# A change to a kernel

A Trainium2 kernel in raw Bass. Each change is traced through the code before it is run; then its result is given, and at the end why.

## The inputs

From the reference program:

~~~python
D_MODEL = 1024
BATCH = 1
SEQ = 256
DEPTH = 2
CHUNK = 64
Q_BLOCK = 128
N_A_LAYERS = DEPTH // 2
N_B_LAYERS = DEPTH - N_A_LAYERS
RWKV_HEAD = 64
RWKV_HEADS = D_MODEL // RWKV_HEAD
DECAY_LORA = 64
ICLR_LORA = 64
GATE_LORA = 160
LNX_EPS = 64e-5
MLA_HEADS = 16
QK_NOPE = 64
QK_ROPE = 32
V_HEAD = 64
Q_LORA = 384
KV_LORA = 256
ROPE_THETA = 10000.0
NEG_INF = -1e30
D_FF = 2816
CONV_W = 3
NORM_EPS = 1e-6
DEPTH_2 = 1
GRID_W = 64
HEAD_DIM = 64
N_Q_HEADS = 8
N_KV_HEADS = 2
Q_PER_KV = N_Q_HEADS // N_KV_HEADS
ATTN_WIDTH = N_Q_HEADS * HEAD_DIM
KV_WIDTH = N_KV_HEADS * HEAD_DIM
AXIAL_DIM = HEAD_DIM // 2
SSD_D_INNER = D_MODEL
SSD_HEADDIM = 64
SSD_HEADS = SSD_D_INNER // SSD_HEADDIM
SSD_GROUPS = 2
SSD_HEADS_PER_GROUP = SSD_HEADS // SSD_GROUPS
SSD_STATE = 128
CONV_K = 5
CHUNK_2 = 128
CONV_CH = SSD_D_INNER + 2 * SSD_GROUPS * SSD_STATE
N_BRANCH = 2
D_FF_2 = ((8 * D_MODEL // 3 + 255) // 256) * 256
EPS = 1e-6
D_IN_PROJ = sum(IN_SPLITS)
def setup_inputs(seed=0):
    out = dict(first_inputs(seed))
    for name, value in second_inputs(seed + 1).items():
        if name != "x":
            out[name + "_2"] = value
    return out
def setup_inputs(seed=0):
    import zlib
    import numpy as np
    out = dict(_drawn_inputs(seed))
    spreads = {}
    factors = {'ffn_conv_b': 5.386,
     'a_w1': 7.915,
     'a_w2': 8.0,
     'q_norm_2': 8.0,
     'k_norm_2': 8.0,
     'conv_b_2': 4.352,
     'd_skip_2': 2.769,
     'norm2_post_2': 2.875,
     'ssd_norm_2': 2.872}
    for name, (base, spread) in spreads.items():
        noise = np.random.default_rng([zlib.crc32(name.encode()), seed]).standard_normal(out[name].shape)
        drawn = base * np.exp(spread * noise) if base else spread * noise
        out[name] = __import__('jax').numpy.asarray(drawn.astype(out[name].dtype))
    for name, factor in factors.items():
        out[name] = (out[name] * factor).astype(out[name].dtype)
    return out
~~~

## The kernel

This version passes the check below. Parts that the changes do not touch are left out, as marked.

~~~python
from contextlib import ExitStack
import numpy as np
import concourse.bass as bass
from concourse import mybir
F32 = mybir.dt.float32
F32R = mybir.dt.float32r
ALU = mybir.AluOpType
ACT = mybir.ActivationFunctionType
AX = mybir.AxisListType.X
P = 128
T = 256
NT = T // P
D = 1024
DC = D // P
HALF = 512
F = 2816
FC = F // P
H = 16
# ... lines 19 to 21 left out
QK = NOPE + ROPE
# ... lines 23 to 33 left out
NEG = -1e30
RING = 4
EARLY = 2
SLOT = 2048
# ... lines 38 to 49 left out
for _name, _n, _dmas in PLAN:
    FIRST[_name] = len(LANDED)
    for _ in range(_n):
# ... lines 53 to 55 left out
        SLOT_WIDTH.append(WIDTH.get(_name, SLOT))
# ... lines 57 to 68 left out
for _q, _tile in enumerate(ROW_TILES):
# ... lines 70 to 74 left out
def constants():
    s, t = np.arange(P)[:, None], np.arange(P)[None, :]
    tok = np.arange(T, dtype=np.float32)
    inv = (1.0 / (10000.0 ** (np.arange(0, ROPE, 2, dtype=np.float32) / ROPE))).astype(np.float32)
    ang = tok[:, None] * inv[None, :]
    c, sn = np.cos(ang), np.sin(ang)
    perm = np.zeros((P, P))
    cosT, sinT = np.zeros((P, T)), np.zeros((P, T))
    half = ROPE // 2
    for lo in range(0, P, ROPE):
        for i in range(half):
            perm[lo + half + i, lo + i] = 1
            perm[lo + i, lo + half + i] = 1
            cosT[lo + i] = cosT[lo + half + i] = c[:, i]
            sinT[lo + i], sinT[lo + half + i] = -sn[:, i], sn[:, i]
    kmask, qmask = np.zeros((P, T)), np.zeros((P, T))
# ... lines 91 to 96 stand in the diff
    axial = lambda a: a.reshape(NT, P, 32).transpose(1, 0, 2).reshape(P, -1)
    return {
        "ident": s == t, "after": s > t, "upto": s <= t, "before": s < t, "from": s >= t,
        "ones": np.ones((P, P)),
        "head_of": s // N == np.arange(2)[None, :], "perm": perm, "cosT": cosT, "sinT": sinT,
# ... lines 102 to 107 stand in the diff
for _k, _v in CONSTANTS.items():
    CONST_AT[_k] = _at
    _at += _v.shape[1]
CONST_W = _at
CONST_SB = CONST_AT["kmask"]
def build(nc, A, const_dram, out):
    with ExitStack() as ctx:
        def sb(name, shape, dtype=F32, stack=ctx):
            return stack.enter_context(nc.sbuf_tensor(name, shape, dtype))
        def sem(name):
            return ctx.enter_context(nc.semaphore(name))
# ... lines 119 to 128 stand in the diff
        stat = sb("stat", [P, 704])
        bank = [ctx.enter_context(nc.psum_tensor(f"bank{i}", [P, HALF], F32)) for i in range(8)]
        stat_used = [0]
# ... lines 132 to 135 left out
        def const(name, lo=0, hi=None):
            w = CONSTANTS[name].shape[1]
            return cst[:, CONST_AT[name] + lo:CONST_AT[name] + (w if hi is None else hi)]
        def col(name, i):
            return cols[:, COL[name] + i:COL[name] + i + 1]
        def bufs(i, n, mem=arena):
            tensor = [m for m, (first, count) in zip(mem, ARENA) if first <= i < first + count][0]
            at = [i - first for first, count in ARENA if first <= i < first + count][0]
            return tensor[:, at:at + n, :].rearrange("p b s -> p (b s)")
        def buf(i, lo=0, hi=SLOT, mem=arena):
            return bufs(i, 1, mem)[:, lo:hi]
# ... lines 147 to 152 left out
        def spread(ap, shape):
            return ap.broadcast_to(shape)
        ident = const("ident")
        po_ss, po_var, po_rstd, pr_ss, pr_var, pr_rstd = (small(n) for n in (4, 2, 2, 4, 2, 2))
        minus_half = small(32)
        landed = [sem(f"landed{r}") for r in range(RING)]
        slot_done = sem("slot_done")
        hi_ready, split_ready = sem("hi_ready"), sem("split_ready")
        x_landed = [sem("x_landed0"), sem("x_landed1")]
        const_landed, rows_landed = sem("const_landed"), sem("rows_landed")
        cols_turned, cols_ready, consts_set = sem("cols_turned"), sem("cols_ready"), sem("consts_set")
        side_landed = sem("side_landed")
        gpost_landed, gpre_landed, kv_landed = (sem(n) for n in ("gpost_landed", "gpre_landed", "kv_landed"))
        x_updated, out_stored = sem("x_updated"), sem("out_stored")
        dve_step = sem("dve_step")
        rows_done, post_mul, post_ss, post_var, post_rstd, pre_ss, pre_var, pre_rstd, xn_ready = (
            sem(n) for n in ("rows_done", "post_mul", "post_ss", "post_var", "post_rstd", "pre_ss", "pre_var", "pre_rstd",
                             "xn_ready"))
        squared, var_ready, rstd_ready = (sem(n) for n in ("squared", "var_ready", "rstd_ready"))
        turned, turn_a, turn_v = sem("turned"), sem("turn_a"), sem("turn_v")
        conv_step, act_done, ffn_prod, ffn_hi, ffn_done = (
            sem(n) for n in ("conv_step", "ffn_act_done", "ffn_prod", "ffn_hi", "ffn_done"))
# ... lines 175 to 179 left out
        EARLY_HI = {FIRST[name] + s: i for name, at in HI_OF.items() for s, i in enumerate(at)}
# ... lines 181 to 206 left out
        def wide2(pe, first, nslots, act2, base, before=None, told=None, between=None, second=None):
# ... lines 208 to 228 left out
        def wide_rows(pe, first, order, act2, base, ahead_of, rows=None, told=None):
# ... lines 230 to 252 left out
        def turn_pe(src, base, a, ready=None):
# ... lines 254 to 276 left out
        def split_act(act, n, rounds_on=0):
            r, w = n % RING, SLOT_WIDTH[n]
            act.wait_ge(landed[r], LANDED[n] + rounds_on * 32)
            nc.scalar.activation(buf(hi_of(n), 0, w, arena12), ring[:, r, 0:w], ACT.Copy).then_inc(hi_ready, 1)
        def split_lo(eng, on, n, rounds_on=0):
            r, w = n % RING, SLOT_WIDTH[n]
            eng.wait_ge(hi_ready, SPLIT_NO[n] + 1 + rounds_on * RING)
            on.tensor_tensor(ring12[:, r, 0:w], ring[:, r, 0:w], buf(hi_of(n), 0, w, arena12).bitcast(F32),
                             ALU.subtract).then_inc(split_ready, 1)
# ... lines 286 to 311 left out
        def turn_dve(dve, turn, a, base, hi, lo=None, parts=(0, 1)):
            for q in parts:
                src = bank[base + 2 * a + q][:, :].rearrange("p (c t) -> p c t", t=P)
                at = (slice(None), slice(4 * q, 4 * q + 4), slice(a * P, (a + 1) * P))
                dve.wait_ge(turn_a, half_turns(turn, a) * 2 + q + 1)
                nc.vector.tensor_tensor(chan(lo, arena12)[at], src, chan(hi, arena12)[at].bitcast(F32),
                                        ALU.subtract).then_inc(turn_v, 1)
# ... lines 319 to 395 left out
        def x_scaled(dve, i, a, dst=XN):
# ... lines 397 to 419 left out
        def gained_lo(dve, name, s, hi, raw, lo, chunks=range(4)):
# ... lines 421 to 426 left out
        def downs_hi(act):
            act.wait_ge(nd_landed, DOWN_LANDED)
            act.wait_ge(ffn_done, FC)
            for i, (name, s) in enumerate(DOWN_SIDE):
                gained_hi(act, name, s, buf(DOWN_HI[i], mem=arena12), buf(DOWN_RAW[i])).then_inc(xs_hi, 1)
        def downs_lo(dve):
            for i, (name, s) in enumerate(DOWN_SIDE):
                dve.wait_ge(xs_hi, DOWN_SPLIT0 + i + 1)
                gained_lo(dve, name, s, buf(DOWN_HI[i], mem=arena12), buf(DOWN_RAW[i]), buf(DOWN_RAW[i], mem=arena12)).then_inc(xs_split, 1)
        def latent_front_act(act):
# ... lines 437 to 443 left out
            gained_hi(act, "q_down", 1, buf(hi_of(n), mem=arena12), ring[:, n % RING, :]).then_inc(hi_ready, 1)
# ... lines 445 to 555 left out
        def early_hi(act, f, p):
            act.wait_ge((side_landed, nd_landed)[p], EARLY_LANDED[f][p])
            nc.scalar.activation(buf(EARLY_HI_AT[f][p], mem=arena12), buf(EARLY_RAW[f][p]), ACT.Copy).then_inc(xs_hi, 1)
        def early_lo(dve, f, p):
            dve.wait_ge(xs_hi, EARLY_SPLIT0[f] + p + 1)
            raw = EARLY_RAW[f][p]
            nc.vector.tensor_tensor(buf(raw, mem=arena12), buf(raw), buf(EARLY_HI_AT[f][p], mem=arena12).bitcast(F32),
                                    ALU.subtract).then_inc(xs_split, 1)
        def ffn_pe(pe, f, i, turn):
            first = FIRST[f"ffn_in{f}"]
# ... lines 566 to 591 left out
            def tile(it, j):
                r = (first + j) % RING
                pe.wait_ge(split_ready, SPLIT_NO[first + j] + 1 + it * RING)
# ... lines 595 to 605 left out
            def rows(k, a, halves=(0, 1)):
# ... lines 607 to 633 left out
        def ffn_act(act, f):
            first = FIRST[f"ffn_in{f}"]
            def tile(it, j):
# ... lines 637 to 640 left out
                else:
                    act.wait_ge(slot_done, first + it * RING + (j + 1))
# ... lines 643 to 652 left out
        def ffn_dve(dve, f):
            first = FIRST[f"ffn_in{f}"]
# ... lines 655 to 659 left out
            def tile(it, j):
                gate, up = bank[seat(j)][:, 0:T], bank[seat(j)][:, T:2 * T]
                conv = conv_acc[seat(j)]
                if f < 2:
                    dve.wait_ge(slot_done, first + it * RING + (j + 1))
# ... lines 665 to 706 left out
        ROWS, ROWS_LATE = 15, 11
        rows = [buf(ROWS, 0, P)] + [buf(ROWS_LATE, D + q * P, D + (q + 1) * P) for q in range(3)]
# ... lines 709 to 1123 left out
        def rwkv_act(act):
# ... lines 1125 to 1197 left out
            for l in range(PAIR_BANKS):
# ... lines 1199 to 1201 left out
                a, first = l // 8, bank_heads(l)[0]
                src = bank[4 + l % 4][:, :].rearrange("p (h x t) -> p h x t", x=2, t=P)
# ... lines 1204 to 1230 left out
            for l in range(PAIR_BANKS):
                a, first = l // 8, bank_heads(l)[0]
# ... lines 1233 to 1235 left out
                src = bank[4 + l % 4][:, :].rearrange("p (h x t) -> p h x t", x=2, t=P)
# ... lines 1237 to 1251 left out
            for g in range(6):
                act.wait_ge(u_mm, before_sweep(SWEEPS + 1) + g + 1)
                if g < 2:
                    dst, src = u0[:, g * HALF:(g + 1) * HALF], bank[g][:, :]
                else:
                    dst = sides(W_U1)[:, :, 4 * (g - 2):4 * (g - 1), :]
                    src = bank[g][:, :].rearrange("p (h x n) -> p x h n", x=2, n=N)
# ... lines 1259 to 1287 left out
        def rwkv_dve(dve):
# ... lines 1289 to 1363 left out
            for l in range(PAIR_BANKS):
                a, first = l // 8, bank_heads(l)[0]
                src = bank[4 + l % 4][:, :].rearrange("p (h x t) -> p h x t", x=2, t=P)
# ... lines 1367 to 1386 left out
                nc.vector.tensor_tensor(m, m, spread(const("upto").unsqueeze(1), [P, H, P]), ALU.mult)
            for l in range(PAIR_BANKS):
                a, first = l // 8, bank_heads(l)[0]
                src = bank[4 + l % 4][:, :].rearrange("p (h x t) -> p h x t", x=2, t=P)
# ... lines 1391 to 1430 left out
                nc.vector.tensor_tensor(heads(W_RK[a]), heads(W_RK[a]), spread(const("upto").unsqueeze(1), [P, H, P]),
                                        ALU.mult).then_inc(rk_masked, 1)
# ... lines 1433 to 1500 left out
        def rwkv_pool(pool):
# ... lines 1502 to 1520 left out
            pool.dma_start(buf(W_LNX, 0, D), A["a_lnx_w"][0].partition_broadcast(P)).then_inc(lnx_landed, 16)
            pool.dma_start(buf(W_LNX, D, 2 * D), A["a_lnx_b"][0].partition_broadcast(P)).then_inc(lnx_landed, 16)
            pool.wait_ge(y_saved, 16)
            pool.wait_ge(solved, 2)
            nc.gpsimd.memset(buf(W_U0, D, 2 * D), 0.0).then_inc(s1_zeroed, 1)
# ... lines 1526 to 1570 left out
        QM = QK + NT
# ... lines 1572 to 1576 left out
        (lat_ready, lat_turned, lat_hi, lat_in, krope_in, nope_evac, vh_evac, q_evac, perm_mm, kv_mm, q_odd, q_roped, s_mm, sm_max,
         sm_exp, p_ready, pt_mm, pt_evac, pv_mm, q_cos) = (
            sem(n) for n in ("lat_ready", "lat_turned", "lat_hi", "lat_in", "krope_in", "nope_evac", "vh_evac",
# ... lines 1580 to 1595 left out
        def mla_pe(pe):
# ... lines 1597 to 1682 left out
            def swapped(s):
# ... lines 1684 to 1688 left out
                nc.tensor.matmul(bank[PERM_BANK[s]][:, T:2 * T], const("perm"), q_raw[s % 2], start=True, stop=True).then_inc(perm_mm, 1)
            v = toks(M_V)
            def scores(h):
                if h == 0:
# ... lines 1693 to 1695 left out
                    pe.wait_ge(kv_landed, 32)
# ... lines 1697 to 1781 left out
        def mla_act(act):
# ... lines 1783 to 1799 left out
            def kv_weights_hi(s):
# ... lines 1801 to 1805 left out
                nc.scalar.activation(buf(KV_W_HI[s], mem=arena12), buf(KV_W[s]), ACT.Copy).then_inc(xs_hi, 1)
# ... lines 1807 to 1890 left out
        def mla_dve(dve):
# ... lines 1892 to 1900 left out
            def latents_lo(a, n):
                for c in LAT_C[n]:
                    dve.wait_ge(lat_hi, 5 * a + LAT_C[n][-1] + 1)
                    nc.vector.scalar_tensor_tensor(lat[1][lat_cells(c, a)], lat_bank(c, a), lat_gain(c),
                                                   lat[0][lat_cells(c, a)].bitcast(F32), ALU.mult, ALU.subtract).then_inc(lat_in, 1)
# ... lines 1906 to 1915 left out
            def kv_weights_lo(s):
                kv_half_lo(s, 0, SLOT).then_inc(xs_split, 1)
# ... lines 1918 to 1930 left out
            kv_half_lo(0, SLOT // 2, SLOT).then_inc(xs_split, 1)
# ... lines 1932 to 1974 left out
            def normalized(q):
# ... lines 1976 to 1980 left out
                for a in range(NT):
                    nc.vector.tensor_tensor(toks(M_O)[:, a, q * HALF:(q + 1) * HALF].rearrange("p (h n) -> p h n", n=N),
                                            bank[O_BANK[q][a]][:, :].rearrange("p (h n) -> p h n", n=N),
                                            spread(inverse[:, :, a:a + 1], [P, 8, N]), ALU.mult).then_inc(o_ready, 1)
            def o_lo(q):
                for a in range(NT):
                    dve.wait_ge(o_in, 4 + 2 * q + a + 1)
                    at = (slice(None), slice(4 * q, 4 * q + 4), slice(a * P, (a + 1) * P))
                    nc.vector.tensor_tensor(chan(M_OT_LO, arena12)[at],
                                            bank[(4, 0)[q] + a][:, :].rearrange("p (c t) -> p c t", t=P),
                                            chan(M_OT, arena12)[at].bitcast(F32), ALU.subtract).then_inc(o_split, 1)
# ... lines 1992 to 2027 left out
        def mla_pool(pool):
            for i, at in enumerate((slice(0, 2), slice(2, 3), slice(3, 4))):
# ... lines 2030 to 2032 left out
            for dst, name in ((kT, "kmask"), (qT, "qmask")):
# ... lines 2034 to 2036 left out
                src = const_dram[QK:QM, CONST_AT[name]:CONST_AT[name] + T]
                pool.dma_start(dst[QK:QM, :, :], src.unsqueeze(1).broadcast_to([NT, H, T])).then_inc(kv_landed, 16)
            for s in range(4):
# ... lines 2040 to 2042 left out
                nc.gpsimd.tensor_tensor(q_cosed[s % 2], q_raw[s % 2], const("cosT"), ALU.mult).then_inc(q_cos, 1)
        B_H, B_XC, B_XS, B_Z, B_GA, B_GS, B_QK, B_QR, B_QT, B_P, B_OT = 0, 1, 3, 4, 5, 6, 7, 8, 9, 10, 12
        B_H_LO, B_OT_LO, B_SQ_LO, B_T2_LO = 11, 9, 1, 9
        B_XF, B_XB, B_LHS, B_CARRY, B_GP, B_E, B_Y, B_SQ = 1, 2, 7, 8, 17, 11, 0, 2
# ... lines 2047 to 2051 left out
        qr = buf(B_QR, 0, NT * HD).rearrange("p (a n) -> p a n", a=NT)
        rot_tmp = [buf(B_QR, NT * HD + i * HD // 2, NT * HD + (i + 1) * HD // 2) for i in range(2)]
        qgT = buf(B_QT, 0, GJ * T).rearrange("p (j t) -> p j t", t=T)
        kgT = buf(B_QT, GJ * T, (GJ + 1) * T)
# ... lines 2056 to 2066 stand in the diff
        d_skip = arena_small[:, 512:512 + H]
        q_gain, k_gain = (arena_small[:, 768 + i * N:768 + (i + 1) * N] for i in range(2))
        qk_ss, qk_var, qk_rstd = (arena_small[:, 540 + 20 * i:560 + 20 * i] for i in range(3))
        g_max, g_nmax, g_sum, g_inv = (arena_small[:, 600 + 16 * i:616 + 16 * i] for i in range(4))
        carry_decay = arena_small[:, 700:700 + 4 * H]
        carry_x = [buf(B_CARRY, d * D, (d + 1) * D) for d in range(2)]
        yg_gain = buf(B_P, 0, D)
        yg_ss, yg_var, yg_rstd = (arena_small[:, 670 + 2 * i:672 + 2 * i] for i in range(3))
        (kv_evac, dt_read, conv2_done, xc_done, qg_evac, z_evac, gate_evac, dt_neg, dt_exp, dt_ln, a_exp,
         adt_ready, qk_roped, qk_turned, qk_in, cb_mm, cb_in, xs_turned, xs_in, xd_f_ready, xd_b_ready) = (
# ... lines 2077 to 2085 stand in the diff
        def q_weights_hi(act):
            act.wait_ge(nd_landed, Q_LANDED)
            act.wait_ge(ffn_done, 2 * FC)
            for s in range(2):
                nc.scalar.activation(buf(Q_HI[s], mem=arena12), buf(Q_RAW[s]), ACT.Copy).then_inc(xs_hi, 1)
        def q_weights_lo(dve):
            for s in range(2):
                dve.wait_ge(xs_hi, Q_SPLIT0 + s + 1)
                nc.vector.tensor_tensor(buf(Q_RAW[s], mem=arena12), buf(Q_RAW[s]), buf(Q_HI[s], mem=arena12).bitcast(F32),
                                        ALU.subtract).then_inc(xs_split, 1)
        def block_pe(pe):
# ... lines 2097 to 2099 left out
            def query(a, chunks):
                for k in chunks:
# ... lines 2102 to 2104 left out
                    w = [buf(at[s], mem=arena12)[:, kk * HALF:(kk + 1) * HALF] for at in (Q_HI, Q_RAW)]
# ... lines 2106 to 2154 left out
            wide2(pe, FIRST["z"], 4, h2, 0, told=first_rows, between=tokens_turned, second=6)
            pe.wait_ge(qk_roped, NT)
# ... lines 2157 to 2163 left out
            pe.wait_ge(adt_ready, 1)
            keep_busy(pe, 4, 3, 3 * P)
            for i, (mask, cells) in enumerate((("after", adt[:, 0, 0:H]), ("upto", adt[:, 1, 0:H]),
# ... lines 2167 to 2172 stand in the diff
                    pe.wait_ge(sm_exp, H + i - 1)
                for a in range(NT):
                    mm = nc.tensor.matmul(bank[g][:, a * T:(a + 1) * T], qgT[g * N:(g + 1) * N, j, a * P:(a + 1) * P],
# ... lines 2176 to 2184 left out
                                                 gp_buf[i % 3][:, a * T + b * P:a * T + (b + 1) * P], ident)
                mm.then_inc(pt_mm, 1)
            def values(i):
# ... lines 2188 to 2194 stand in the diff
                    mm = nc.tensor.matmul(bank[3][g * N:(g + 1) * N, (j % 2) * T:(j % 2 + 1) * T],
                                          vg[:, b, g * N:(g + 1) * N], gpt_buf[i % 2][:, b * T:(b + 1) * T],
# ... lines 2197 to 2202 stand in the diff
                    turn_p(k - 1)
                if k >= 2:
                    values(k - 2)
# ... lines 2206 to 2212 left out
            wide2(pe, FIRST["gates"], 4, h2, 4, before=first_gate, between=attention_step)
            wide2(pe, FIRST["gates"] + 4, 4, h2, 4, between=second_gate)
            attention_step(GH)
# ... lines 2216 to 2230 stand in the diff
            xf, xb = toks(B_XF), toks(B_XB)
            def mix_tokens(h):
                pe.wait_ge(m_ready, h + 1)
                hv = slice(h * N, (h + 1) * N)
                for a in range(NT):
                    for i, xd in enumerate((xf, xb)):
                        mm = by_columns(bank[4 + 2 * a + h // 8][:, (h % 8) * N:(h % 8 + 1) * N],
                                        e_buf[h % E_BUFS][:, (2 * i + a) * P:(2 * i + a + 1) * P], xd[:, a, hv], i == 0, i == 1)
                mm.then_inc(ssd_mm, 1)
            def carry(d):
                pe.wait_ge(carried, d + 1)
                if d == 0:
                    pe.wait_ge(o_split, 8 + 2)
                else:
                    pe.wait_ge(off_scaled, 2)
                for g in range(2):
                    nc.tensor.matmul(bank[2 + g][:, :], cb[g][:, 4 + d, :], carry_x[d][:, g * HALF:(g + 1) * HALF],
                                     start=True, stop=True).then_inc(off_mm, 1)
# ... lines 2249 to 2260 left out
            pe.wait_ge(e_ready, H)
            pe.wait_ge(off_scaled, 4)
            def y_turn(a):
                pe.wait_ge(yn_ready, a + 1)
# ... lines 2265 to 2285 left out
            pe.wait_ge(off_scaled, 4)
            wide_rows(pe, FIRST["attn_proj"], ((0, 0), (0, 1), (1, 0), (1, 1)), chan2(B_OT, B_OT_LO), 0, attention_rows,
                  told=attn_rows)
            wide_rows(pe, FIRST["ssd_proj"], PAIRS_ORDER, chan2(B_SQ, B_SQ_LO), 4, ssd_rows, told=first_rows)
            wide_rows(pe, FIRST["w_out"], HALVES_ORDER, chan2(B_T2, B_T2_LO), 4, out_rows, rows=4)
        def block_act(act):
# ... lines 2292 to 2323 left out
            act.wait_ge(first_rows, 1)
# ... lines 2325 to 2328 left out
            act.wait_ge(carry_mm, 1)
            nc.scalar.activation(carry_decay, bank[3][:, 0:4 * H], ACT.Exp).then_inc(carry_ready, 1)
            def exps(i):
                act.wait_ge(sm_max, H + i + 1)
                if i >= 3:
                    act.wait_ge(pt_mm, H + i - 2)
                for a in range(NT):
                    op = nc.scalar.activation(gp_buf[i % 3][:, a * T:(a + 1) * T], bank[i % GKV][:, a * T:(a + 1) * T], ACT.Exp,
# ... lines 2337 to 2342 stand in the diff
                    act.wait_ge(pv_mm, H + i - 1)
                nc.scalar.activation(gpt_buf[i % 2], bank[2][:, :], ACT.Copy).then_inc(pt_evac, 1)
            def first_gate():
# ... lines 2346 to 2351 left out
            def outputs(b):
                act.wait_ge(pv_mm, H + 4 * (b + 1))
                nc.scalar.activation(buf(B_OT, b * HALF, (b + 1) * HALF, arena12), bank[3][:, :], ACT.Copy).then_inc(o_in, 1)
            for k in range(GH):
# ... lines 2356 to 2361 stand in the diff
                    outputs(0)
                ahead(act, FIRST["gates"] + k + 2, split_act)
            evac(GH - 1)
            for h in range(H):
# ... lines 2366 to 2369 left out
                act.wait_ge(seg_mm, h + 1)
                if h >= E_BUFS:
                    act.wait_ge(ssd_mm, h - E_BUFS + 1)
                nc.scalar.activation(e_buf[h % E_BUFS], bank[h % 2][:, :], ACT.Exp).then_inc(e_ready, 1)
            second_gate()
            for a in range(NT):
                act.wait_ge(yz_ready, a + 1)
# ... lines 2377 to 2389 left out
        def block_dve(dve):
# ... lines 2391 to 2402 left out
            for a in range(NT):
                op = nc.vector.scalar_tensor_tensor(adt[:, a, :], a_log[:, 0, :], -1.0, dt[:, a, :], ALU.mult, ALU.mult)
# ... lines 2405 to 2409 left out
            for c in range(XC):
# ... lines 2411 to 2416 left out
                for j in (0, 1, 3, 4):
                    shift = j - 2
                    dst = slice(max(0, -shift), T - max(0, shift))
                    src = slice(max(0, shift), T - max(0, -shift))
# ... lines 2421 to 2428 left out
            for g in range(2):
# ... lines 2430 to 2434 left out
                nc.vector.tensor_copy(cb[g][:, 4:6, :], blocks[:, 1:3, :]).then_inc(cb_in, 1)
# ... lines 2436 to 2438 left out
            for gain, lo, n in ((q_gain, 0, GH), (k_gain, GH, GKV)):
                cells = qk[:, :, lo * N:(lo + n) * N].rearrange("p a (h n) -> p a h n", n=N)
                op = nc.vector.tensor_tensor(cells, cells, spread(gain.unsqueeze(1).unsqueeze(1), [P, NT, n, N]), ALU.mult)
            link(dve, op)
            for a in range(NT):
                src = qk[:, a, :].rearrange("p (h r n) -> p h r n", r=2, n=32)
                dst = qr[:, a, :].rearrange("p (h r n) -> p h r n", r=2, n=32)
                t0, t1 = (x.rearrange("p (h r n) -> p h r n", r=2, n=16) for x in rot_tmp)
                cos, sin = (spread(const(n, a * 32, (a + 1) * 32).rearrange("p (r n) -> p r n", r=2).unsqueeze(1),
                                   [P, nh, 2, 16]) for n in ("acos", "asin"))
                x1, x2 = src[:, :, :, 0:16], src[:, :, :, 16:32]
                for lo, f1, f2, op in ((0, cos, sin, ALU.subtract), (16, sin, cos, ALU.add)):
# ... lines 2451 to 2455 left out
                last.then_inc(qk_roped, 1)
                dve.wait_ge(qk_roped, a + 1)
# ... lines 2458 to 2461 left out
            nc.vector.tensor_copy(buf(B_QT, 0, HALF), bank[0][:, :]).then_inc(qk_in, 1)
            nc.vector.tensor_copy(buf(B_QT, HALF, 2 * HALF), bank[1][:, :]).then_inc(qk_in, 1)
# ... lines 2464 to 2478 left out
            def outputs(b):
                dve.wait_ge(o_in, 8 + b + 1)
                at = slice(b * HALF, (b + 1) * HALF)
                nc.vector.tensor_tensor(buf(B_OT_LO, mem=arena12)[:, at], bank[3][:, :], buf(B_OT, mem=arena12)[:, at].bitcast(F32),
                                        ALU.subtract).then_inc(o_split, 1)
            by_head = lambda ap: ap.rearrange("p a (h n) -> p a h n", n=N)
            xs, xf, xb = (by_head(toks(m)) for m in (B_XS, B_XF, B_XB))
            def sources(k):
                if k == 1:
                    dve.wait_ge(xs_in, 4)
                    nc.vector.tensor_tensor(xf, xs, spread(dt[:, :, 0:H].unsqueeze(3), [P, NT, H, N]), ALU.mult).then_inc(xd_f_ready, 1)
                elif k == 2:
                    dve.wait_ge(cb_in, 2)
                    nc.vector.tensor_tensor(xb, xs, spread(dt[:, :, H:2 * H].unsqueeze(3), [P, NT, H, N]), ALU.mult).then_inc(xd_b_ready, 1)
                elif k == 3:
                    dve.wait_ge(xd_b_ready, 1)
                    nc.vector.tensor_tensor(xs, xs, spread(d_skip.unsqueeze(1).unsqueeze(3), [P, NT, H, N]), ALU.mult).then_inc(dx_ready, 1)
                elif k == 4:
                    dve.wait_ge(carry_ready, 1)
                    for d, xd in enumerate((xf[:, 0], xb[:, 1])):
# ... lines 2499 to 2511 stand in the diff
                if k == 5:
# ... lines 2513 to 2520 stand in the diff
                                        ALU.mult).then_inc(m_ready, 1)
            def off_diagonal(d, g):
                dve.wait_ge(off_mm, 2 * d + g + 1)
                decay = carry_decay[:, (2 * d + 1) * H + 8 * g:(2 * d + 1) * H + 8 * (g + 1)]
                nc.vector.tensor_tensor(carry_x[d][:, g * HALF:(g + 1) * HALF].rearrange("p (h n) -> p h n", n=N),
                                        bank[2 + g][:, :].rearrange("p (h n) -> p h n", n=N),
                                        spread(decay.unsqueeze(2), [P, 8, N]), ALU.mult).then_inc(off_scaled, 1)
            def carried_on(d, g):
                dve.wait_ge(off_scaled, 2 * d + g + 1)
# ... lines 2530 to 2532 left out
                if g == 1:
                    op.then_inc(dx_ready, 1)
            def second_gate():
                after_slots(dve, "gates", 8)
                for j in range(4):
# ... lines 2538 to 2545 stand in the diff
                if h in (4, 5):
                    off_diagonal(0, h - 4)
                if h in (6, 7):
# ... lines 2549 to 2556 left out
            dve.wait_ge(ssd_mm, H)
            dve.wait_ge(dx_ready, 1 + NT)
# ... lines 2559 to 2570 left out
            def mixed(a):
                if a == 0:
                    dve.wait_ge(gate_evac, 9)
                    dve.wait_ge(first_rows, 2)
# ... lines 2575 to 2581 left out
            for a in range(NT):
# ... lines 2583 to 2586 left out
                nc.vector.tensor_tensor(y[:, a, :], y[:, a, :], toks(B_Z)[:, a, :], ALU.mult).then_inc(yz_ready, 1)
# ... lines 2588 to 2590 left out
            dve.wait_ge(yg_gain_landed, 16)
            for a in range(NT):
                dve.wait_ge(rstd_ready, 10 + a + 1)
                nc.vector.scalar_tensor_tensor(y[:, a, :], y[:, a, :], yg_rstd[:, a:a + 1], yg_gain, ALU.mult,
                                               ALU.mult).then_inc(yn_ready, 1)
# ... lines 2596 to 2609 left out
        def block_params_sp(sp):
# ... lines 2611 to 2613 left out
            for dst, names in ((dt_bias, ("dt_bias_f_2", "dt_bias_b_2")), (a_log, ("a_log_f_2", "a_log_b_2"))):
                for i, name in enumerate(names):
                    sp.dma_start(dst[:, 0, i * H:(i + 1) * H], A[name][0].partition_broadcast(P)).then_inc(side_landed, 16)
            sp.dma_start(d_skip, A["d_skip_2"][0].partition_broadcast(P)).then_inc(side_landed, 16)
        def block_pool(pool):
            pool.wait_ge(adt_ready, 1)
            pool.wait_ge(split_ready, SPLIT_NO[FIRST["xbc"] + 1] + 1)
            for n in range(FIRST["xbc"] + 2, FIRST["z"] + 2):
                split_lo(pool, nc.gpsimd, n)
# ... lines 2623 to 2635 stand in the diff
        def weights_sp(sp):
            def into(n, width=SLOT):
                if n >= RING:
                    sp.wait_ge(slot_done, n - RING + 1)
                return ring[:, n % RING, 0:width]
            def send(n, dst, src):
                sp.dma_start(dst, src).then_inc(landed[n % RING], 16)
            def rows_of(name, w, chunks, slots=None):
                count = {k: c for k, c, _ in PLAN}[name]
                for s in slots or range(count):
                    n = FIRST[name] + s
                    dst = into(n, chunks * w.shape[1]).rearrange("p (k n) -> p k n", k=chunks)
                    send(n, dst, w[s * chunks * P:(s + 1) * chunks * P, :].rearrange("(k p) n -> p k n", p=P))
            def columns_of(name, w, width, slots=None):
                chunks = w.shape[0] // P
# ... lines 2651 to 2654 left out
            def early_in(f, p, w_in):
                src = w_in.rearrange("(k p) (g n) -> p k g n", p=P, g=2)
                dst = buf(EARLY_RAW[f][p]).rearrange("p (k g n) -> p k g n", k=DC, g=2)
                for g in range(2):
                    sp.dma_start(dst[:, :, g, :], src[:, :, g, p * P:(p + 1) * P]).then_inc((side_landed, nd_landed)[p], 16)
            def ffn(f, w_in, w_out):
                src = w_in.rearrange("(k p) (g n) -> p k g n", p=P, g=2)
                first = FIRST[f"ffn_in{f}"]
                def tile(it, j):
                    r = (first + j) % RING
                    sp.wait_ge(slot_done, it * RING + (first + j - RING + 1))
# ... lines 2666 to 2668 left out
                    for g in range(2):
                        sp.dma_start(dst[:, :, g, :], src[:, :, g, at]).then_inc(landed[r], 16)
# ... lines 2671 to 2673 left out
                for s in range(FC // 2):
                    if f == 0 and s in (4, 7):
                        sp.wait_ge(ffn_done, FC)
                        for i in ((0, 1) if s == 4 else (2,)):
                            name, q = DOWN_SIDE[i]
                            src = A["kv_w_down"] if name == "kv_down" else A["q_w_down"][0]
                            sp.dma_start(buf(DOWN_RAW[i], 0, 4 * DOWN_W[name]).rearrange("p (k n) -> p k n", k=4),
                                         src[q * HALF:(q + 1) * HALF, :].rearrange("(k p) n -> p k n", p=P)).then_inc(nd_landed, 16)
# ... lines 2682 to 2725 left out
            for s in range(2):
                dst = buf(KV_W[s]).rearrange("p (k x h n) -> p k x h n", k=2, x=2, n=N)
                src = A["kv_w_up"][:, s * D:(s + 1) * D].rearrange("(k p) (h x n) -> p k x h n", p=P, x=2, n=N)
                for k in range(2):
                    for x in range(2):
                        sp.dma_start(dst[:, k, x], src[:, k, x]).then_inc(KV_IN[s][0], 16)
            for s in range(4):
                n = FIRST["q_up"] + s
                dst = into(n, 3 * 4 * QK).rearrange("p (k n) -> p k n", k=3)
                src = A["q_w_up"][0][:, s * 4 * QK:(s + 1) * 4 * QK].rearrange("(k p) (h n) -> p k h n", p=P, n=QK)
# ... lines 2736 to 2768 left out
            sp.wait_ge(seg_mm, H)
# ... lines 2770 to 2772 left out
            sp.wait_ge(yn_ready, NT)
# ... lines 2774 to 2885 left out
def kernel(**inputs):
# ... lines 2887 to 2895 left out
    const_dram = nc.dram_tensor("constants", (P, CONST_W), F32, kind="ExternalInput").ap()
# ... lines 2897 to 2900 left out
~~~

## The check

Each version is built for the chip and then run in the instruction-level simulator with its race detector on. The run must end, and the outputs must be finite and agree with the reference within bounds. A version can fail by a data race, a semaphore race, a deadlock, NaN or inf, wrong values, a read of memory that it has not written, or a refusal by the build. The simulator fills memory that was never written with NaN and refuses most reads of bytes that still belong to an earlier tile.

## Change 1, to the kernel above

~~~diff
--- before.py
+++ after.py
@@ -91,6 +91,11 @@
     for i in range(NT):
         kmask[QK + i, (2 * i + 1) * N:(2 * i + 2) * N] = 1
         qmask[QK + i, 2 * i * N:(2 * i + 1) * N] = NEG
+    head = np.arange(H)
+    seg_side, seg_rows = np.zeros((P, H, P)), np.zeros((P, 4, P))
+    for lo in (0, 32):
+        seg_side[lo + head, head] = 1
+        seg_rows[64 + lo + np.arange(4), np.arange(4)] = -1
     ktok = lambda a: a.reshape(NT, P, half).transpose(1, 0, 2).reshape(P, -1)
     inv2 = (10000.0 ** (-np.arange(0, 32, 2, dtype=np.float32) / 32)).astype(np.float32)
     a2 = np.stack([(tok // 64)[:, None] * inv2, (tok % 64)[:, None] * inv2], 1)
@@ -102,6 +107,8 @@
         "kcos": ktok(c), "ksin": ktok(sn),
         "acos": axial(np.cos(a2)), "asin": axial(np.sin(a2)),
         "kmask": kmask, "qmask": qmask,
+        "seg_side": seg_side.reshape(P, -1), "seg_rows": seg_rows.reshape(P, -1),
+        "seg_ident": s == t, "seg_mask": NEG * np.concatenate([s > t, s > t, s < t, s < t], 1),
     }
 CONSTANTS = {k: np.asarray(v, np.float32) for k, v in constants().items()}
 CONST_AT, _at = {}, 0
@@ -119,10 +126,11 @@
         with ExitStack() as first:
             ring = sb("ring", [P, RING, SLOT], F32, first)
             arena = [sb(f"arena{i}", [P, n, SLOT], F32, first) for i, n in ARENA]
+            cst = sb("cst", [P, CONST_SB], F32, first)
         ring12 = sb("ring12", [P, RING, SLOT], F32R)
         arena12 = [sb(f"arena12_{i}", [P, n, SLOT], F32R) for i, n in ARENA]
+        cst12 = sb("cst12", [P, CONST_SB], F32R)
         x_sb = sb("x_sb", [P, NT, D])
-        cst = sb("cst", [P, CONST_SB])
         cols = sb("cols", [P, 4 * P])
         gpost, gpre = sb("gpost", [P, D]), sb("gpre", [P, D])
         unread = sb("unread", [P, 2, HALF], mybir.dt.bfloat16)
@@ -2056,11 +2064,15 @@
         gp_buf = [buf(B_P, 0, HALF), buf(B_P, HALF, 2 * HALF), buf(B_GP, 0, HALF)]
         gpt_buf = [buf(B_P, (2 + i) * HALF, (3 + i) * HALF) for i in range(2)]
         cb = [buf(B_GP, HALF + g * 768, HALF + (g + 1) * 768).rearrange("p (n l) -> p n l", l=P) for g in range(2)]
-        seg_lhs = [buf(B_LHS, i * HALF, (i + 1) * HALF).rearrange("p (n l) -> p n l", l=P) for i in range(2)]
+        SEG_K, SEG_ROWS = 100, (B_LHS, 3 * HALF, SLOT)
+        SEG_SIDES = ((B_LHS, 0, 10), (B_QT, 10, 6))
+        side_cells = lambda at, first, n: (at, first * P, (first + n) * P)
+        seg_rows, seg_sides = buf(*SEG_ROWS, arena12), [buf(*side_cells(*side), arena12) for side in SEG_SIDES]
+        seg_ident, seg_mask = (cst12[:, CONST_AT[name]:CONST_AT[name] + n] for name, n in (("perm", P), ("cosT", HALF)))
+        seg_dram = nc.dram_tensor("seg_rows_turned", (2, H, 4, P), F32R, kind="Internal").ap()
+        seg_saved, seg_landed, SEG_LANDED0 = lnx_landed, kv_landed, 32
         E_BUFS = 4
         e_buf = [buf(B_E, i * HALF, (i + 1) * HALF) for i in range(E_BUFS)]
-        odd_lhs_ready = s1_zeroed
-        seg_masks = cst[:, CONST_AT["after"]:CONST_AT["after"] + 4 * P].rearrange("p (m t) -> p m t", t=P)[:, 0:4:2, :]
         arena_small = buf(B_OT, GJ * T, SLOT)
         (dt_bias, a_log, dt_x, dt_n, dt_e, dt_l, dt, adt) = (
             arena_small[:, i * 64:(i + 1) * 64].rearrange("p (a h) -> p a h", a=NT) for i in range(8))
@@ -2077,9 +2089,9 @@
             sem(n) for n in ("kv_evac", "dt_read", "conv2_done", "xc_done", "qg_evac", "z_evac",
                              "gate_evac", "dt_neg", "dt_exp", "dt_ln", "a_exp", "adt_ready", "qk_roped", "qk_turned",
                              "qk_in", "cb_mm", "cb_in", "xs_turned", "xs_in", "xd_f_ready", "xd_b_ready"))
-        (carry_mm, carry_ready, carried, off_mm, off_scaled, lhs_ready, seg_mm, e_ready, m_ready, ssd_mm, dx_ready, yz_ready, yn_ready, yg_gain_landed, first_rows,
+        (carry_mm, carry_ready, carried, off_mm, off_scaled, rows_split, seg_mm, e_ready, m_ready, ssd_mm, dx_ready, yz_ready, yn_ready, yg_gain_landed, first_rows,
          attn_gated, mix_ready) = (
-            sem(n) for n in ("carry_mm", "carry_ready", "carried", "off_mm", "off_scaled", "lhs_ready", "seg_mm", "e_ready", "m_ready", "ssd_mm", "dx_ready", "yz_ready", "yn_ready",
+            sem(n) for n in ("carry_mm", "carry_ready", "carried", "off_mm", "off_scaled", "rows_split", "seg_mm", "e_ready", "m_ready", "ssd_mm", "dx_ready", "yz_ready", "yn_ready",
                              "yg_gain_landed", "first_rows", "attn_gated", "mix_ready"))
         attn_rows = cb_mm
         B_MIX, B_T2, B_DX, B_GATED = 11, 10, 3, 3
@@ -2167,6 +2179,13 @@
                                                ("before", adt[:, 1, H:2 * H]), ("from", adt[:, 0, H:2 * H]))):
                 mm = nc.tensor.matmul(bank[3][:, i * H:(i + 1) * H], const(mask), cells, start=True, stop=True)
             mm.then_inc(carry_mm, 1)
+            def cumulated():
+                pe.wait_ge(carry_ready, 1)
+                for d, mask in enumerate(("upto", "from")):
+                    for a in range(NT):
+                        mm = nc.tensor.matmul(bank[3][0:H, (2 * d + a) * P:(2 * d + a + 1) * P], adt[:, a, d * H:(d + 1) * H],
+                                              const(mask), start=True, stop=True)
+                mm.then_inc(carry_mm, 1)
             def scores(i):
                 j, g = i // GKV, i % GKV
                 if i >= 2:
@@ -2188,7 +2207,7 @@
                 j, g = i // GKV, i % GKV
                 pe.wait_ge(pt_evac, H + i + 1)
                 if i == 0:
-                    pe.wait_ge(carry_ready, 1)
+                    pe.wait_ge(rows_split, 1)
                 if i == 4:
                     pe.wait_ge(o_split, 8 + 1)
                 for b in range(NT):
@@ -2197,6 +2216,8 @@
                                           start=(b == 0), stop=(b == NT - 1))
                 mm.then_inc(pv_mm, 1)
             def attention_step(k):
+                if k == 1:
+                    cumulated()
                 if k < GH:
                     scores(k)
                 if 1 <= k <= GH:
@@ -2216,15 +2237,13 @@
             def segments(h):
                 if h < 2:
                     pe.wait_ge(sm_exp, H + GH - 1 + h)
-                if h >= 2 and h % 2 == 1:
-                    pe.wait_ge(odd_lhs_ready, 1 + h // 2)
-                else:
-                    pe.wait_ge(lhs_ready, h + 1 if h < 2 else 2 + h // 2)
+                if h == 0:
+                    pe.wait_ge(seg_landed, SEG_LANDED0 + 16 * 9)
                 if h >= 2:
                     pe.wait_ge(e_ready, h - 1)
-                for n, right in enumerate(("upto", "upto", "from", "from")):
-                    mm = nc.tensor.matmul(bank[h % 2][:, n * P:(n + 1) * P], seg_lhs[h % 2][:, n, :], const(right), start=True, stop=True)
-                mm.then_inc(seg_mm, 1)
+                nc.tensor.matmul(bank[h % 2][:, :], seg_ident, seg_mask, start=True, stop=False)
+                nc.tensor.matmul(bank[h % 2][:, :], seg_sides[h // 10][0:SEG_K, h % 10 * P:(h % 10 + 1) * P], seg_rows[0:SEG_K, :],
+                                 start=False, stop=True).then_inc(seg_mm, 1)
             segments(0)
             segments(1)
             attention_step(GH + 1)
@@ -2337,6 +2356,10 @@
                                               bias=g_nmax[:, 2 * i + a:2 * i + a + 1], scale=GQA_SCALE,
                                               accum_out=g_sum[:, 2 * i + a:2 * i + a + 1])
                 op.then_inc(sm_exp, 1)
+            def rows_hi():
+                act.wait_ge(carry_mm, 2)
+                act.wait_ge(seg_landed, SEG_LANDED0 + 16 * 5)
+                nc.scalar.activation(seg_rows[0:H, :], bank[3][0:H, :], ACT.Copy).then_inc(carry_ready, 1)
             def evac(i):
                 act.wait_ge(pt_mm, H + i + 1)
                 if i >= 2:
@@ -2356,6 +2379,8 @@
                 if k == 4:
                     first_gate()
                 exps(k)
+                if k == 1:
+                    rows_hi()
                 if k >= 1:
                     evac(k - 1)
                 if k == 5:
@@ -2499,13 +2524,10 @@
                         nc.vector.tensor_tensor(carry_x[d].rearrange("p (h n) -> p h n", n=N), xd,
                                                 spread(carry_decay[:, 2 * d * H:(2 * d + 1) * H].unsqueeze(2), [P, H, N]),
                                                 ALU.mult).then_inc(carried, 1)
-            def left_sides(h):
-                if h >= 2:
-                    dve.wait_ge(seg_mm, h - 1)
-                cells = adt.rearrange("p a (d h) -> p d a h", d=2)[:, :, :, h:h + 1]
-                nc.vector.tensor_tensor(seg_lhs[h % 2].rearrange("p (d a) l -> p d a l", d=2),
-                                        spread(seg_masks.unsqueeze(2), [P, 2, NT, P]), spread(cells, [P, 2, NT, P]),
-                                        ALU.mult).then_inc(lhs_ready, 1)
+            def rows_lo():
+                dve.wait_ge(carry_ready, 2)
+                nc.vector.tensor_tensor(seg_rows[32:32 + H, :], bank[3][0:H, :], seg_rows[0:H, :].bitcast(F32),
+                                        ALU.subtract).then_inc(rows_split, 1)
             for k in range(GH):
                 maxima(k)
                 normalize(k)
@@ -2513,8 +2535,8 @@
                     outputs(0)
                 ahead(dve, FIRST["gates"] + k + 2, split_dve)
                 sources(k)
-                if k in (5, 6):
-                    left_sides(k - 5)
+                if k == 1:
+                    rows_lo()
             def matrices(h):
                 dve.wait_ge(e_ready, h + 1)
                 nc.vector.tensor_tensor(e_buf[h % E_BUFS], e_buf[h % E_BUFS], cb[h // 8][:, 0:4, :].rearrange("p n l -> p (n l)"),
@@ -2538,8 +2560,6 @@
                     nc.vector.tensor_copy(buf(B_GS, j * HALF, (j + 1) * HALF), bank[4 + j][:, :]).then_inc(gate_evac, 1)
             second_gate()
             for h in range(H):
-                if h + 2 < H and h % 2 == 0:
-                    left_sides(h + 2)
                 matrices(h)
                 if h == 2:
                     outputs(1)
@@ -2623,13 +2643,25 @@
                 if n == FIRST["xbc"] + 3:
                     pool.wait_ge(var_ready, 9 + 1)
                     nc.gpsimd.tensor_tensor(qk_rstd, qk_var, minus_half[:, 0:NT * (GH + GKV)], ALU.pow).then_inc(rstd_ready, 1)
+            pool.wait_ge(qk_roped, NT)
+            for at, first, n in SEG_SIDES:
+                cells = slice(CONST_AT["seg_side"] + first * P, CONST_AT["seg_side"] + (first + n) * P)
+                pool.dma_start(buf(*side_cells(at, first, n), arena12), const_dram[:, cells].bitcast(F32R)).then_inc(seg_landed, 16)
+            pool.dma_start(seg_rows, const_dram[:, CONST_AT["seg_rows"]:CONST_AT["seg_rows"] + HALF].bitcast(F32R)).then_inc(seg_landed, 16)
+            for dst, name in ((seg_ident, "seg_ident"), (seg_mask, "seg_mask")):
+                src = const_dram[:, CONST_AT[name]:CONST_AT[name] + CONSTANTS[name].shape[1]]
+                pool.dma_start(dst, src.bitcast(F32R)).then_inc(seg_landed, 16)
+            pool.wait_ge(rows_split, 1)
+            rows = seg_rows.rearrange("p (n t) -> p n t", t=P)
+            for x in range(2):
+                pool.dma_start(seg_dram[x], rows[32 * x:32 * x + H]).then_inc(seg_saved, 16)
+            pool.wait_ge(seg_saved, SEG_LANDED0 + 32)
+            for x in range(2):
+                for at, first, n in SEG_SIDES:
+                    cells = buf(*side_cells(at, first, n), arena12)[64 + 32 * x:64 + 32 * x + 4].rearrange("n (h t) -> n h t", t=P)
+                    pool.dma_start(cells, seg_dram[x, first:first + n].rearrange("h n t -> n h t")).then_inc(seg_landed, 16)
             pool.wait_ge(pv_mm, H + GH)
             pool.dma_start(yg_gain, A["ssd_norm_2"][0].partition_broadcast(P)).then_inc(yg_gain_landed, 16)
-            for h in range(3, H, 2):
-                pool.wait_ge(seg_mm, h - 1)
-                cells = adt.rearrange("p a (d h) -> p d a h", d=2)[:, :, :, h:h + 1]
-                nc.gpsimd.tensor_tensor(seg_lhs[1].rearrange("p (d a) l -> p d a l", d=2), spread(seg_masks.unsqueeze(2), [P, 2, NT, P]),
-                                        spread(cells, [P, 2, NT, P]), ALU.mult).then_inc(odd_lhs_ready, 1)
             for a in range(NT):
                 pool.wait_ge(var_ready, 10 + a + 1)
                 nc.gpsimd.tensor_tensor(yg_rstd[:, a:a + 1], yg_var[:, a:a + 1], minus_half[:, 0:1], ALU.pow).then_inc(rstd_ready, 1)
~~~

### Trace

1. Hunks in order.
   - `constants()`: adds `seg_side` [128, 2048], `seg_rows` [128, 512], `seg_ident` [128, 128] and `seg_mask` [128, 512], after `qmask`.
   - Allocation: `cst` moves into the `first` stack, and an F32R `cst12` is added after `arena12`.
   - Names: `SEG_SIDES` in buffers 7 and 9, `seg_rows` in buffer 7 columns 1536:2048, `seg_ident` over `perm`, `seg_mask` over `cosT`. A DRAM tensor is added, `kv_landed` and `lnx_landed` are reused, and `seg_lhs` and `seg_masks` go.
   - `lhs_ready` becomes `rows_split`.
   - PE: `cumulated()` writes bank 3, `values(0)` waits on `rows_split`, and `segments` becomes two matmuls.
   - ACT: `rows_hi`. DVE: `rows_lo` replaces `left_sides`.
   - Pool: nine input DMAs and two stores replace the odd-head loop.

2. Is the mathematics the same? Before, block n gave the sum over k of after[k,l]·adt[k]·upto[k,t], the sum over l<k≤t. `cumulated` gives C[h,t] = Σ adt[k,h]·upto[k,t], so C[t]−C[l] is that sum for l≤t.
   - Backward, `from` gives the sum over k≥t, and C[t]−C[l] is t≤k<l, which matches before/from.
   - Block order n=2d+a matches upto, upto, from, from.
   - `seg_mask` puts −1e30 at l>t for n=0,1 and at l<t for n=2,3. Those cells become exp(−1e30)=0 instead of 1 or an overflow. On the diagonal the same hi and lo numbers cancel.

3. Contraction rows, K=100. For h=0, side row 0 is 1 and row 32 is 1, so hi and lo of C[0] are added. Side rows 64..67 and 96..99 hold C[h,n,l] for hi and lo; `seg_rows` there is −1 only in its own block n.
   - Rows 16..31, 48..63 and 68..95 are zeros from the constant DMAs, so no unwritten byte enters.
   - h=9: `h // 10`=0, columns 1152:1280. h=10: second side, local columns 0:128, loaded from constant columns 1280:1408. h=15: local 640:768, which ends the 768-column view.

4. Does `cst12` cover the bytes of `cst`? Both follow a ring and the same arena list with equal sizes, and the first stack closes before `ring12` is allocated. This is how `arena` and `arena12` alias, so the two views coincide. `CONST_SB` is still the start of `kmask`, and the new constants lie after `qmask`, so SBUF does not grow.

5. Overwriting `perm`, `cosT`, `sinT`: `seg_mask` is 512 wide, exactly `cosT` plus `sinT`, which adjoin in the dictionary. Their printed readers are in the MLA: the `perm` matmul on PE and the `cosT` multiply on Pool. Pool starts the DMAs after `pool.wait_ge(qk_roped, NT)`, deep in the following block. `acos` and `asin` are separate cells. The body of `keep_busy` is left out.

6. Buffer 7. `qk` takes NT·10·64=1280 columns, and sides take 0:1280. Can the DMA land while `qk` is being read? The rope reads feed `last.then_inc(qk_roped, 1)`, twice, and Pool waits for 2. Columns 1280:1536 stay free, whatever lives there. Earlier users of 1536:2048 are in left-out lines.
   - Buffer 9: `qgT` is 0:1024, `kgT` 1024:1280, and the side starts at 1280. `outputs(b)` writes `B_OT_LO` at 0:512 and 512:1024, clear of it. The B_T2_LO use comes after `ssd_mm` reaches H, which follows every `seg_mm`.

7. Semaphore counts. The printed `kv_landed` increments are 2×16=32, and PE waits for 32. The new DMAs are 2+1+2=5, so 112 is `32+16*5`; then 4 more, so 176 is `32+16*9`. Each wait equals the full sum issued so far, so no partial completion can meet it. Between the groups Pool waits on `rows_split`, behind DVE's wait `carry_ready` 2, behind ACT's wait for 112.
   - `lnx_landed`: the two printed loads make 32, the two stores make 64, and the wait is `SEG_LANDED0 + 32`=64. The old waits precede the block by data flow.

8. Is the DRAM round trip ordered? Stores read `seg_rows` after `rows_split` 1, and loads are issued after 64. The Trainium skill says a dependent DMA must wait for the full completion count, and this one does. Shapes: `rows[0:16]` is [16,4,128] onto [16,4,128]; the load is [10 or 6,4,128] rearranged to [4,n,128], with dim 0 the partition. All F32R transfers are issued from Pool, where even a cast is legal by the Trainium skill's DMA page.

9. Bank 3. The carry matmuls fill 0:64, ACT reads them into `carry_decay` and raises `carry_ready` to 1. `cumulated` waits for 1, writes 512 columns on partitions 0:16, and raises `carry_mm` to 2. ACT reads (waits 2) and raises `carry_ready` to 2; DVE reads after it; `rows_split` 1 releases `values(0)`. ACT and DVE never overlap on the bank, nor does PE. `sources(4)` still waits `carry_ready` 1, first met before that, with the needed data already written.

10. Engine legality. `rows_lo` has one PSUM input at partition 0, one SBUF input at partition 0, and output at partition 32, 16 rows. There is one SBUF input, so no quadrant mismatch between SBUF inputs. Both `segments` matmuls have F32R operands on both sides, 512 columns, one bank, start then stop. Side and rows both start at partition 0.

11. Deadlock? DVE k=1 runs `maxima(1)` and `normalize(1)`, which needs `exps(1)`; ACT issues that before `rows_hi`. `rows_hi` needs `cumulated`, first in PE step 1, and the Pool constants, which need only `qk_roped`. DVE's `ahead` at k=1 needs ACT's `ahead`, after `evac(0)`, which needs `turn_p(0)` in PE step 1. PE blocks on `rows_split` only in step 2, after `scores(2)` and `turn_p(1)`. `turn_p(1)` needs `normalize(1)`, ahead of `rows_lo` on DVE. No cycle. Pool reaches `pv_mm` H+GH after its DMAs, and PE waits for 176 only in `segments(0)`, after `values` up to GH−2.

12. Removed waits. PE's `lhs_ready` and `odd_lhs_ready` guarded only `seg_lhs`. `segments` keeps `sm_exp` for h<2 and `e_ready` h−1 otherwise: h=2 waits 1, h=15 waits 14, so bank h%2 has been read. `matrices` waits `e_ready`. `sp.wait_ge(seg_mm, H)` still follows the last reader of the sides.

13. Accuracy: hi plus lo keeps nearly all of a float32 in products with 1 or −1, so the error is the rounding of a prefix sum over 128 tokens, small in the exponent.

14. Weighing: no printed line shows a fault. The riskiest access is Pool's DMA into buffers 7 and 9 and the constant cells, closed by `pool.wait_ge(qk_roped, NT)`. Remaining doubt sits in unprinted users of those columns and in the builder's view of the F32R bitcast from DRAM. The forecast is a pass.

Verdict before the run: it passes the check (chance of passing: 77 in 100).

### Result

The version passed the check. It also gave the right result on a Trainium2 chip.

## Why change 1 passed

A near version produced NaN or inf:

~~~text
NonfiniteError: dt.float32@bank1_set:[[512, 128], [1, 512]]_acted has 2974 nonfinite elements, 4.5379638671875%
~~~

From that version to this one (the hunks that bear on the fault; one other is left out):

~~~diff
--- before.py
+++ after.py
@@ -109,4 +109,5 @@
         "kmask": kmask, "qmask": qmask,
         "seg_side": seg_side.reshape(P, -1), "seg_rows": seg_rows.reshape(P, -1),
+        "seg_ident": s == t, "seg_mask": NEG * np.concatenate([s > t, s > t, s < t, s < t], 1),
     }
 CONSTANTS = {k: np.asarray(v, np.float32) for k, v in constants().items()}
@@ -126,8 +127,9 @@
             ring = sb("ring", [P, RING, SLOT], F32, first)
             arena = [sb(f"arena{i}", [P, n, SLOT], F32, first) for i, n in ARENA]
+            cst = sb("cst", [P, CONST_SB], F32, first)
         ring12 = sb("ring12", [P, RING, SLOT], F32R)
         arena12 = [sb(f"arena12_{i}", [P, n, SLOT], F32R) for i, n in ARENA]
+        cst12 = sb("cst12", [P, CONST_SB], F32R)
         x_sb = sb("x_sb", [P, NT, D])
-        cst = sb("cst", [P, CONST_SB])
         cols = sb("cols", [P, 4 * P])
         gpost, gpre = sb("gpost", [P, D]), sb("gpre", [P, D])
@@ -2067,4 +2069,5 @@
         side_cells = lambda at, first, n: (at, first * P, (first + n) * P)
         seg_rows, seg_sides = buf(*SEG_ROWS, arena12), [buf(*side_cells(*side), arena12) for side in SEG_SIDES]
+        seg_ident, seg_mask = (cst12[:, CONST_AT[name]:CONST_AT[name] + n] for name, n in (("perm", P), ("cosT", HALF)))
         seg_dram = nc.dram_tensor("seg_rows_turned", (2, H, 4, P), F32R, kind="Internal").ap()
         seg_saved, seg_landed, SEG_LANDED0 = lnx_landed, kv_landed, 32
@@ -2236,9 +2239,10 @@
                     pe.wait_ge(sm_exp, H + GH - 1 + h)
                 if h == 0:
-                    pe.wait_ge(seg_landed, SEG_LANDED0 + 16 * 7)
+                    pe.wait_ge(seg_landed, SEG_LANDED0 + 16 * 9)
                 if h >= 2:
                     pe.wait_ge(e_ready, h - 1)
+                nc.tensor.matmul(bank[h % 2][:, :], seg_ident, seg_mask, start=True, stop=False)
                 nc.tensor.matmul(bank[h % 2][:, :], seg_sides[h // 10][0:SEG_K, h % 10 * P:(h % 10 + 1) * P], seg_rows[0:SEG_K, :],
-                                 start=True, stop=True).then_inc(seg_mm, 1)
+                                 start=False, stop=True).then_inc(seg_mm, 1)
             segments(0)
             segments(1)
@@ -2536,7 +2540,6 @@
             def matrices(h):
                 dve.wait_ge(e_ready, h + 1)
-                nc.vector.scalar_tensor_tensor(e_buf[h % E_BUFS], e_buf[h % E_BUFS], 1.0,
-                                               cb[h // 8][:, 0:4, :].rearrange("p n l -> p (n l)"), ALU.min,
-                                               ALU.mult).then_inc(m_ready, 1)
+                nc.vector.tensor_tensor(e_buf[h % E_BUFS], e_buf[h % E_BUFS], cb[h // 8][:, 0:4, :].rearrange("p n l -> p (n l)"),
+                                        ALU.mult).then_inc(m_ready, 1)
             def off_diagonal(d, g):
                 dve.wait_ge(off_mm, 2 * d + g + 1)
@@ -2646,4 +2649,7 @@
                 pool.dma_start(buf(*side_cells(at, first, n), arena12), const_dram[:, cells].bitcast(F32R)).then_inc(seg_landed, 16)
             pool.dma_start(seg_rows, const_dram[:, CONST_AT["seg_rows"]:CONST_AT["seg_rows"] + HALF].bitcast(F32R)).then_inc(seg_landed, 16)
+            for dst, name in ((seg_ident, "seg_ident"), (seg_mask, "seg_mask")):
+                src = const_dram[:, CONST_AT[name]:CONST_AT[name] + CONSTANTS[name].shape[1]]
+                pool.dma_start(dst, src.bitcast(F32R)).then_inc(seg_landed, 16)
             pool.wait_ge(rows_split, 1)
             rows = seg_rows.rearrange("p (n t) -> p n t", t=P)
~~~

The easiest place to break is the exponent. The old left side made the forbidden triangle an empty sum, so `ACT.Exp` saw 0 there. The new `C[t]−C[l]` is the negated sum of `adt` over the tokens between. The decays are negative (`a_log` times -1.0 times `dt`), so it is positive and can pass float32's exponential range.

`nc.tensor.matmul(bank[h % 2][:, :], seg_ident, seg_mask, start=True, stop=False)` closes this. It puts -1e30 at l>t in blocks 0 and 1 and at l<t in blocks 2 and 3, and the second matmul, `start=False`, adds the differences. By the Trainium skill's PSUM page the first flag clears the bank's bits over the written quadrants and the second matmul accumulates. Both cover 128 partitions and 512 columns, so Exp gives 0 there.

The near version lacked that matmul. Its message names the activation's result from bank1, so an odd head: 2974 of 65536 cells are nonfinite. Its DVE `ALU.min` with 1.0 came after Exp had written them. The rule met is the checker's, from the message: an activation's result must be finite. On a chip the later min would likely have hidden the overflow; not run.

The trace in hindsight. The forecast was right. Step 2 decided it: it found that the mask replaces "1 or an overflow" by exp(−1e30)=0, and the near version's run, without the mask, shows that overflow. Step 14 then ranked Pool's DMA as the riskiest access instead; no run points there. Steps 5, 6 and 11 rest partly on left-out lines: the body of `keep_busy`, other users of buffers 7 and 9, and the bodies of `maxima` and `normalize`. The pass settles, for the simulator, the doubt about the F32R bitcast from DRAM and those columns; the separate chip result shows right values there.

To carry over. When a masked product inside an exponent is replaced by a difference of prefix sums, check the sign and size of the cells outside the triangle, and that the mask is added before Exp, not clamped after it.
